# A change to a kernel

A Trainium2 kernel in raw Bass. Each change is traced through the code before it is run; then its result is given, and at the end why.

## The inputs

From the reference program:

~~~python
D_MODEL = 1024
BATCH = 1
SEQ = 256
DEPTH = 1
D_MIX = D_MODEL
LRU_WIDTH = D_MIX // 4
LRU_BLOCKS = 4
LRU_CONV = 4
LRU_C = 8.0
HG_HEADS = 4
HG_DK = 64
HG_DV = 64
HG_CHUNK = 64
ATT_HEADS = 8
ATT_HD = 64
MOBA_BLOCK = 256
MOBA_TOPK = 3
Q_BLOCK = 64
D_FF = 4 * D_MODEL
EPS = 1e-6
NEG = -1e30
TINY = 1e-30
SPLITS = (LRU_WIDTH, LRU_WIDTH,
          HG_HEADS * HG_DK, HG_HEADS * HG_DK, HG_HEADS * HG_DV, HG_HEADS * HG_DV,
          ATT_HEADS * ATT_HD, ATT_HEADS * ATT_HD, ATT_HEADS * ATT_HD)
D_IN = sum(SPLITS)
D_OUT_CAT = LRU_WIDTH + HG_HEADS * HG_DV + ATT_HEADS * ATT_HD
GLA_HEADS = 4
GLA_DK = 128
GLA_DV = 256
GLA_RANK = 16
GLA_TAU = 16.0
GLA_CHUNK = 64
GLA_QK = GLA_HEADS * GLA_DK
GLA_V = GLA_HEADS * GLA_DV
SGU_GROUPS = 8
SGU_CH = D_MODEL // SGU_GROUPS
SGU_W = SGU_GROUPS * SGU_CH
SGU_CHUNK = 128
PEER_HEADS = 8
PEER_NKEYS = 128
PEER_NEXP = PEER_NKEYS * PEER_NKEYS
PEER_DQ = 256
PEER_TOPK = 16
PEER_BLOCK = 128
IN_WIDTH = sum(IN_SIZES)
def setup_inputs(seed=0):
    out = dict(first_inputs(seed))
    for name, value in second_inputs(seed + 1).items():
        if name != "x":
            out[name + "_2"] = value
    return out
def setup_inputs(seed=0):
    import zlib
    import numpy as np
    out = dict(_drawn_inputs(seed))
    spreads = {}
    factors = {'lru_ba': 8.0,
     'lru_bx': 8.0,
     'hg_norm_w': 4.724,
     'lru_out_norm': 2.936,
     'b_ada_2': 4.011,
     'norm1_w_2': 8.0,
     'b_alpha_2': 8.0,
     'gla_norm_w_2': 8.0,
     'sgu_ln_w_2': 8.0,
     'sgu_ln_b_2': 8.0,
     'sgu_b_2': 8.0,
     'norm2_w_2': 8.0,
     'peer_w_q_2': 8.0,
     'peer_keys1_2': 8.0,
     'peer_keys2_2': 8.0,
     'peer_down_2': 8.0,
     'peer_up_2': 8.0,
     'final_norm_w_2': 2.818}
    for name, (base, spread) in spreads.items():
        noise = np.random.default_rng([zlib.crc32(name.encode()), seed]).standard_normal(out[name].shape)
        drawn = base * np.exp(spread * noise) if base else spread * noise
        out[name] = __import__('jax').numpy.asarray(drawn.astype(out[name].dtype))
    for name, factor in factors.items():
        out[name] = (out[name] * factor).astype(out[name].dtype)
    return out
~~~

## The kernel

This version passes the check below. Parts that the changes do not touch are left out, as marked.

~~~python
import concourse.bass as bass
from concourse import mybir
from concourse.alu_op_type import AluOpType as ALU
from contextlib import ExitStack
import numpy as np
F32 = mybir.dt.float32
F32R = mybir.dt.float32r
U32 = mybir.dt.uint32
BF16 = mybir.dt.bfloat16
ACT = mybir.ActivationFunctionType
AX = mybir.AxisListType
P = 128
D = 1024
T = 256
TT = T // P
KC = D // P
EPS = 1e-6
TINY = 1e-30
NEXP_ROWS = 128
R = 4
# ... lines 21 to 28 left out
T_WOUT2 = T_IN2_M + N_IN2_M
T_WQ = T_WOUT2 + N_WOUT2
# ... lines 31 to 33 left out
HALF = N_PEER // 2
# ... lines 35 to 43 left out
    before = GROUPS[:GROUPS.index(group)]
# ... lines 45 to 64 left out
def acc_filled(group, bank):
    before = GROUPS[:GROUPS.index(group)]
    n = sum(4 if g in TRANSPOSES else 3 for g in before) + bank + 1
    if group == "wout" and bank == 2:
        return n + 2
    return n - 1 if group == "mlp_T" and bank < 2 else n
# ... lines 71 to 98 left out
class Steps:
    def __init__(self, eng, sem):
        self.eng, self.sem, self.n = eng, sem, 0
    def __call__(self, ins):
        ins.then_inc(self.sem, 1)
        self.n += 1
        return self.n
    def sync(self):
        self.eng.wait_ge(self.sem, self.n)
def build(nc, x, stream, ada, cols, rows, lru_w, hgmask, causal, alibi, iota, walr, wup, sguw, keys, out):
    ctx = ExitStack()
    with ctx:
# ... lines 111 to 113 left out
        def S(name):
            if name not in sems:
                sems[name] = ctx.enter_context(nc.semaphore(name))
            return sems[name]
        raw = sb("raw", [P, R, 1024])
        whi = sb("whi", [P, R, 1024], F32R)
        wlo = sb("wlo", [P, R, 1024], F32R)
        xhl = sb("xhl", [P, 2, KC, T], F32R)
        xh, xl = xhl[:, 0], xhl[:, 1]
# ... lines 123 to 131 left out
        xres = xs[:, :].rearrange("p (a d) -> p a d", a=TT)
# ... lines 133 to 149 left out
        xn = take(2048, TT, D)
# ... lines 151 to 154 left out
        gate1 = take(1024)
# ... lines 156 to 237 left out
        bank = [ctx.enter_context(nc.psum_tensor(f"bank{i}", [P, 512], F32)) for i in range(8)]
# ... lines 239 to 244 left out
        def c_(name, j=None, n=1):
            a, b = COLS[name]
            return col[:, a:b] if j is None else col[:, a + j:a + j + n]
        def s_(k, n=2):
            return st[:, 2 * k:2 * k + n]
        in2_sq = st[:, 40:44]
        SS = dict(mix=0, lru=1, att=2, mlp=3, fin=4, n1=5, sgm=6, sgv=7, n2=8, last=9, sgs=10, out=10)
# ... lines 252 to 254 left out
        hi_done, lo_done, tile_used = S("hi_done"), S("lo_done"), S("tile_used")
        acc_ready = S("acc_ready")
# ... lines 257 to 259 left out
        def _(sp):
            def tile(slot, row, free):
                if free is not None:
                    sp.wait_ge(lo_done, free)
                sp.dma_start(raw[:, slot, :], stream[bass.ds(row, P), :]).then_inc(raw_full[slot], 16)
            tile(0, 0, None)
            x_halves = x.rearrange("p (a d) -> p a d", a=TT)
            sp.dma_start(xres[:, :, 0:512], x_halves[:, :, 0:512]).then_inc(S("x_in0"), 16)
            sp.dma_start(ident[:, :], iota[:, P:2 * P]).then_inc(S("ident_in"), 16)
            sp.dma_start(col[:, :], cols).then_inc(S("col_in"), 16)
            sp.dma_start(xres[:, :, 512:1024], x_halves[:, :, 512:1024]).then_inc(S("x_in1"), 16)
# ... lines 271 to 276 left out
            sp.dma_start(gate1, rows[:, 5 * D:6 * D].to_broadcast([P, D])).then_inc(S("gate1_b"), 16)
            def ada_tile(n, row=None, free=None):
                if free is None and n >= R:
                    free = n - R + 1
                if free is not None:
                    sp.wait_ge(ada_used, free)
                src = ada[n * P:(n + 1) * P, :] if row is None else ada[bass.ds(row, P), :]
                sp.dma_start(adar[:, n % R, :], src).then_inc(ada_full[n % R], 16)
# ... lines 285 to 324 left out
            for n in range(T_IN2_M + 24, T_WOUT2 + 8):
# ... lines 326 to 334 left out
            for n in range(T_WQ, T_WQ + 8):
                tile(n % R, n * P, n - R + 1)
                if n == T_WQ + 2:
# ... lines 338 to 344 left out
            for n in range(T_WQ + 8, T_WQ + 8 + R):
# ... lines 346 to 350 left out
            with sp.Fori(0, (T_UP + HALF - T_WQ) // R - 1) as i:
                for u in range(R):
                    tile(u, i * (R * P) + (T_WQ + 8 + R + u) * P, i * R + (T_WQ + 8 + u + 1))
# ... lines 354 to 369 left out
        def _(pool):
            def lo(slot, count):
                pool.wait_ge(hi_done, count)
                nc.gpsimd.tensor_tensor(wlo[:, slot, :], raw[:, slot, :], whi[:, slot, :].bitcast(F32),
                                        ALU.subtract).then_inc(lo_done, 1)
# ... lines 375 to 381 left out
            def rs(name, tt=None):
                a = 2 * (RS_AT + SS[name])
                return st[:, a:a + 2] if tt is None else st[:, a + tt:a + tt + 1]
            def root(sem, count, total, dst, scale):
                pool.wait_ge(sem, count)
                own(nc.gpsimd.tensor_scalar(dst, total, scale, EPS, ALU.mult, ALU.add))
# ... lines 388 to 403 left out
            root(S("squares"), squared("att"), s_(SS["att"]), rs("att"), 1.0 / 512)
            los(T_WOUT + R + 2, T_IN2_F + R - 1)
            for tt in range(TT):
                pool.wait_ge(S("both_sq"), tt + 1)
                nc.gpsimd.tensor_tensor(rs("n1", tt), rs("n1", tt), neghalf[:, 0:1], ALU.pow).then_inc(S("roots"), 1)
            root(S("squares"), squared("fin"), s_(SS["fin"]), rs("fin"), 1.0 / D)
            pool.wait_ge(S("in2_left"), 2)
            los(T_IN2_F + R - 1, T_IN2_M + 8 + R - 1)
            lo((T_IN2_M + 11) % R, T_IN2_M + 12)
            root(S("squares"), squared("sgv"), s_(SS["sgv"]), rs("sgv"), 1.0 / D)
            los(T_IN2_M + 12, T_IN2_M + 40 + R - 1)
            root(S("gla_ss"), 8, gss, grs, 1.0 / 256)
            los(T_IN2_M + 40 + R - 1, T_WQ + 1)
# ... lines 417 to 424 stand in the diff
            nc.gpsimd.tensor_tensor(rs("n2", 1), rs("n2", 1), neghalf[:, 0:1], ALU.pow).then_inc(S("roots"), 1)
            pool.wait_ge(S("wq_right"), 1)
            pool.wait_ge(S("wq_left"), 1)
            los(T_WQ + 1, T_END)
            for tt in range(TT):
                part, dst = s_(SS["last"])[:, tt:tt + 1], rs("out", tt)
                pool.wait_ge(S("last_sq"), 2 * tt + 1)
                own(nc.gpsimd.tensor_scalar(part, in2_sq[:, 2 * tt:2 * tt + 1], 1.0 / D, EPS, ALU.mult, ALU.add))
                pool.wait_ge(S("last_sq"), 2 * tt + 2)
                own.sync()
                own(nc.gpsimd.tensor_scalar(dst, in2_sq[:, 2 * tt + 1:2 * tt + 2], 1.0 / D, part, ALU.mult, ALU.add))
                own.sync()
                nc.gpsimd.tensor_tensor(dst, dst, neghalf[:, 0:1], ALU.pow).then_inc(S("roots"), 1)
        @block.scalar
        def _(act):
            def hi(slot, group, used):
                act.wait_ge(raw_full[slot], group * 16 + 16)
                if used is not None:
                    act.wait_ge(tile_used, used)
                nc.scalar.activation(whi[:, slot, :], raw[:, slot, :], ACT.Copy).then_inc(hi_done, 1)
# ... lines 445 to 456 left out
            def sums(src, tt, n, scratch, dst, done):
                nc.scalar.activation(scratch[:, tt, 0:n], src, ACT.Square, accum_out=dst[:, tt:tt + 1])\
# ... lines 459 to 461 left out
            def upper_among(group, gains, banks):
                for b in banks:
                    act.wait_ge(acc_ready, acc_filled(group, b))
                    for j in range(2):
                        k = 2 * b + j
                        last = nc.scalar.activation(xh[:, k, :], bank[T_BANKS[b]][:, j * T:(j + 1) * T], ACT.Copy,
                                                    scale=gains[:, k:k + 1])
                    last.then_inc(S("turned_hi"), 1)
            def upper(group, gains=None, first=0, banks=range(4)):
                for b in banks:
                    act.wait_ge(acc_ready, acc_filled(group, b))
                    if gains is None:
                        last = nc.scalar.activation(xh[:, 2 * b:2 * b + 2, :],
                                                    bank[first + b][:, :].rearrange("p (a t) -> p a t", a=2), ACT.Copy)
                    else:
                        for k, src in halves(b):
                            last = nc.scalar.activation(xh[:, k, :], src, ACT.Copy, scale=gains[:, k:k + 1])
                    last.then_inc(S("turned_hi"), 1)
            def upper_shifted(group, gains, shifts, n_affine, at):
                for pair in range(2):
                    act.wait_ge(acc_ready, acc_filled(group, 2 * pair + 1))
                    for k, src in halves(2 * pair + 1, at):
                        own(nc.scalar.activation(src, src, ACT.Identity, scale=gains[:, k:k + 1], bias=shifts[:, k:k + 1]))
                    act.wait_ge(S("affine"), n_affine + pair + 1)
                    own.sync()
                    for b in (2 * pair, 2 * pair + 1):
                        nc.scalar.activation(xh[:, 2 * b:2 * b + 2, :],
# ... lines 489 to 492 left out
            upper("mix_T", c_("mix"), banks=(0, 1))
            hi(1, 0, None)
            upper("mix_T", c_("mix"), banks=(2, 3))
            act.wait_ge(S("x_in0"), 16)
            act.wait_ge(S("x_in1"), 16)
            for tt in range(TT):
                sums(xres[:, tt, :], tt, D, xn, s_(SS["mix"]), S("squares"))
# ... lines 500 to 511 left out
            nc.scalar.activation(bank[1][:, :].rearrange("p (a b) -> p a b", a=2), zF[:, 2:4, :], ACT.Square)\
# ... lines 513 to 543 left out
            nc.scalar.activation(bank[0][:, :].rearrange("p (a b) -> p a b", a=2), lb_, ACT.Square)\
# ... lines 545 to 552 left out
            def head_exp(h):
# ... lines 554 to 556 left out
                for tt, (a, b) in enumerate(((0, 128), (128, 384))):
                    last = nc.scalar.activation(pp[:, h % 2, a:b], sc[:, h % 2, a:b], ACT.Exp,
                                                bias=nmx[:, 2 * h + tt:2 * h + tt + 1], scale=-1.0,
                                                accum_out=psm[:, 2 * h + tt:2 * h + tt + 1])
# ... lines 561 to 566 left out
            def y_upper(b):
                act.wait_ge(acc_ready, acc_filled("y_T", b))
                for j in range(2):
                    k = 2 * b + j
                    last = nc.scalar.activation(xh[:, k, :], bank[Y_BANKS[b]][:, j * T:(j + 1) * T], ACT.Copy,
# ... lines 572 to 593 left out
            act.wait_ge(tile_used, T_WOUT)
# ... lines 595 to 604 left out
            for tt in range(TT):
                act.wait_ge(S("att_y"), tt + 1)
                act.wait_ge(S("squares"), squared("lru"))
                sums(y[:, tt, 512:1024], tt, 512, xn, s_(SS["att"]), S("squares"))
# ... lines 609 to 613 left out
            sums(xres[:, 0, :], 0, D, xn, s_(SS["mlp"]), S("squares"))
# ... lines 615 to 617 left out
            sums(xres[:, 1, :], 1, D, xn, s_(SS["mlp"]), S("squares"))
            upper_of(T_FFN + 3, T_FFN + R)
            def unit(slot, used, n):
                act.wait_ge(tile_used, used)
                u_, w_ = bank[4 + slot][:, 0:T], bank[4 + slot][:, T:2 * T]
                nc.scalar.activation(u_, u_, ACT.Relu).then_inc(S("ffn_relu"), 1)
                act.wait_ge(S("ffn_relu"), n)
                nc.scalar.activation(uh[:, slot, :], u_, ACT.Square)
                nc.scalar.activation(w_, u_, ACT.Square).then_inc(S("ffn_act"), 1)
            def units(base, count):
                def his_of(i, n0):
                    for n in (base + 3 + n0 * 2, base + 4 + n0 * 2):
                        hi(n % R, i + n // R if i is not None else n // R,
                           i * R + (n + 1 - R) if i is not None else n + 1 - R)
# ... lines 632 to 642 left out
            for tt in range(TT):
                act.wait_ge(S("x2_done"), 2 * tt + 2)
                sums(xres[:, tt, :], tt, D, over_xg, s_(SS["fin"]), S("squares"))
                for b in (2 * tt, 2 * tt + 1):
                    act.wait_ge(S("x2_weighted"), b + 1)
                    nc.scalar.activation(over_z[:, b * 512:(b + 1) * 512], bank[b][:, :], ACT.Square,
                                         accum_out=in2_sq[:, b:b + 1]).then_inc(S("in2_sq"), 1)
            for tt in range(TT):
                act.wait_ge(S("in2_sq"), 2 * tt + 2)
                act.wait_ge(S("roots"), rooted(f"in2{tt}"))
                nc.scalar.activation(xn[:, tt, 512:1024], bank[2 * tt + 1][:, :], ACT.Copy, scale=rs("n1", tt))\
# ... lines 654 to 657 left out
            def read_out(group, tiles_end, dst, func, sum_to=None):
                for b in range(4):
                    if b < 3:
                        act.wait_ge(acc_ready, acc_filled(group, b))
                    else:
                        act.wait_ge(tile_used, tiles_end)
                    extra = {} if sum_to is None else dict(accum_out=sum_to[:, b:b + 1])
# ... lines 665 to 683 left out
            for tt in range(TT):
                nc.scalar.activation(xn[:, tt, :], msv[:, tt, :], ACT.Square, bias=s_(SS["sgm"])[:, tt:tt + 1],
                                     accum_out=s_(SS["sgv"])[:, tt:tt + 1]).then_inc(S("squares"), 1)
# ... lines 687 to 723 left out
            nc.scalar.activation(xn, mr, ACT.Sigmoid).then_inc(S("r_sig"), 1)
# ... lines 725 to 728 left out
            for tt in range(TT):
                for h in range(4):
                    nc.scalar.activation(xn[:, tt, h * T:(h + 1) * T],
                                         bank[4 + 2 * tt + h // 2][:, (h % 2) * T:(h % 2 + 1) * T], ACT.Square,
                                         accum_out=gss[:, 4 * tt + h:4 * tt + h + 1]).then_inc(S("gla_ss"), 1)
            def merged_upper(b):
                tt, ks = b // 2, slice(4 * (b % 2), 4 * (b % 2) + 4)
                act.wait_ge(acc_ready, acc_filled("merged_T", b))
                nc.scalar.activation(xh[:, ks, tt * P:(tt + 1) * P], bank[4 + b][:, :].rearrange("p (a t) -> p a t", a=4),
                                     ACT.Copy).then_inc(S("turned_hi"), 1)
            upper_of(T_IN2_M + 40 + 3, T_WOUT2 + 2)
            for b in range(3):
                act.wait_ge(acc_ready, acc_filled("m_gb", b))
                nc.scalar.activation(bank[b][:, :], bank[b][:, :], ACT.Sigmoid).then_inc(S("gb_out"), 1)
            merged_upper(0)
            upper_of(T_WOUT2 + 2, T_WOUT2 + 3)
            act.wait_ge(tile_used, T_IN2_M + 48)
            nc.scalar.activation(bank[3][:, :], bank[3][:, :], ACT.Sigmoid).then_inc(S("gb_out"), 1)
            merged_upper(1)
            upper_of(T_WOUT2 + 3, T_WOUT2 + 4)
            merged_upper(2)
            merged_upper(3)
            upper_of(T_WOUT2 + 4, T_WQ)
            upper_of(T_WQ, T_WQ + 1)
# ... lines 753 to 764 stand in the diff
            act.wait_ge(S("gain_set"), 2)
            upper_shifted("wq_T", gain[:, 8:16], mod[:, 16:24], 2, range(4))
            upper_of(T_WQ + 2, T_WQ + R)
            his(T_WQ + R, T_PEER + R)
            act.wait_ge(S("spilled"), 32)
            def expert_units(c, i):
                k = i * R if i is not None else 0
                if c < HALF:
                    act.wait_ge(tile_used, k + (T_PEER + c + 1))
                else:
                    act.wait_ge(S("expert_sum"), k + (c - HALF + 1))
                dst = arena[:, c * T:(c + 1) * T] if i is None else arena[:, bass.ds(i * (R * T) + c * T, T)]
                src = bank[(4 if c < HALF else 1) + c % 2][:, 0:T]
                nc.scalar.activation(dst, src, ACT.Gelu).then_inc(S("expert_act"), 1)
                n = T_PEER + c + R
                hi(n % R, (i + n // R) if i is not None else n // R, k + (n + 1 - R))
# ... lines 781 to 800 left out
            def expert_upper(c, i, ahead=True):
                k = i * R if i is not None else 0
                if not (c < R and i is None):
                    act.wait_ge(tile_used, k + (T_UP + c + 1 - R))
                if not (c == 0 and i is None):
                    act.wait_ge(S("u_lo"), k + c)
                src = arena[:, c * T:(c + 1) * T] if i is None else arena[:, bass.ds(i * (R * T) + c * T, T)]
                nc.scalar.activation(xh[:, c % R, :], src, ACT.Copy)
                nc.scalar.activation(bank[5][:, 0:T], src, ACT.Copy).then_inc(S("u_hi"), 1)
                n = T_UP + c + 2
                if ahead and n >= T_UP + R:
                    hi(n % R, (i + n // R) if i is not None else n // R, k + (n + 1 - R))
            act.wait_ge(tile_used, T_UP)
# ... lines 814 to 825 left out
            for b in range(4):
                act.wait_ge(S("x4_done"), b + 1)
                at = (b // 2, slice((b % 2) * 512, (b % 2 + 1) * 512))
                nc.scalar.activation(last_sq[:, at[0], at[1]], xres[:, at[0], at[1]], ACT.Square,
                                     accum_out=in2_sq[:, b:b + 1]).then_inc(S("last_sq"), 1)
# ... lines 831 to 840 left out
        def _(pe):
            def f_tile(slot, count, dst, turned=None, ks=range(KC)):
                pe.wait_ge(lo_done, count)
                for k in ks:
                    if turned and k % 2 == 0:
                        pe.wait_ge(S("turned_lo"), turn(turned, 4, k // 2 + 1))
                    h_, l_ = whi[:, slot, k * P:(k + 1) * P], wlo[:, slot, k * P:(k + 1) * P]
                    nc.tensor.matmul(dst, h_, xh[:, k, :], start=(k == 0), stop=False)
                    nc.tensor.matmul(dst, h_, xl[:, k, :], start=False, stop=False)
                    last = nc.tensor.matmul(dst, l_, xh[:, k, :], start=False, stop=(k == KC - 1))
                if KC - 1 in ks:
                    last.then_inc(tile_used, 1)
            def first_two(base, turned, between):
                for ks in (range(KC // 2), range(KC // 2, KC)):
# ... lines 855 to 858 left out
            def f_tile_wide(slot, count, dst, turned=None):
                pe.wait_ge(lo_done, count)
                for k in range(KC):
                    if turned and k % 2 == 0:
                        pe.wait_ge(S("turned_lo"), turn(turned, 4, k // 2 + 1))
                    h_, l_ = whi[:, slot, k * P:(k + 1) * P], wlo[:, slot, k * P:(k + 1) * P]
                    if k < KC - 1:
                        nc.tensor.matmul(dst, h_, xhl[:, :, k, :], start=(k == 0), stop=False)
                        nc.tensor.matmul(dst[:, 0:T], l_, xh[:, k, :], start=False, stop=False)
                    else:
                        nc.tensor.matmul(dst[:, 0:T], l_, xh[:, k, :], start=False, stop=False)
                        nc.tensor.matmul(dst, h_, xhl[:, :, k, :], start=False, stop=True).then_inc(tile_used, 1)
            def m_tile(slot, count, ah, al, group=None, start=False, final=False, banks=range(4),
                       used=True):
                pe.wait_ge(lo_done, count)
                start = start or group is not None
                for b in banks:
                    tt, half = b // 2, b % 2
                    cs = slice(half * 512, (half + 1) * 512)
                    ts = slice(tt * P, (tt + 1) * P)
                    if group is not None:
                        name, n = acc_freed(group, b)
                        pe.wait_ge(S(name), n)
                    nc.tensor.matmul(bank[b][:, :], ah[:, ts], whi[:, slot, cs], start=start, stop=False)
                    nc.tensor.matmul(bank[b][:, :], ah[:, ts], wlo[:, slot, cs], start=False, stop=False)
                    last = nc.tensor.matmul(bank[b][:, :], al[:, ts], whi[:, slot, cs], start=False, stop=final)
                    if used and b == banks[-1]:
                        last.then_inc(tile_used, 1)
                    elif final:
                        last.then_inc(acc_ready, 1)
            def m_group(a, group, turned=None, before=lambda k: None, within={}):
                for k in range(KC):
# ... lines 891 to 893 left out
                    def part(**kw):
                        m_tile((a + k) % R, a + k + 1, xh[:, k, :], xl[:, k, :], group if k == 0 else None,
                               final=(k == KC - 1), **kw)
                    if k in within:
                        part(banks=(0, 1), used=False)
                        within[k]()
                        part(banks=(2, 3))
                    else:
                        part()
            def m_group_by_banks(a, group, late, turned=None, before=lambda k: None, within={}, ahead=lambda b, k: None,
                                 order=range(4)):
                def tile(k, **kw):
                    m_tile((a + k) % R, a + k + 1, xh[:, k, :], xl[:, k, :], final=(k == KC - 1), **kw)
                for k in range(KC - late):
# ... lines 908 to 911 left out
                    if k in within:
                        tile(k, banks=(0, 1), used=False, **kw)
                        within[k]()
                        tile(k, banks=(2, 3), **kw)
                    else:
                        tile(k, **kw)
                for b in order:
                    for k in range(KC - late, KC):
# ... lines 920 to 922 left out
                        tile(k, banks=(b,), used=b == 3)
            def turn_of(group, src, ready, tt, bs):
                for b in bs:
# ... lines 926 to 930 left out
                    for j in range(2):
                        k = 2 * b + j
                        last = nc.tensor.transpose(bank[turn_bank(group, b)][:, j * T + tt * P:j * T + (tt + 1) * P],
                                                   src[:, tt, k * P:(k + 1) * P], ident[:, :])
                    if tt:
                        last.then_inc(acc_ready, 1)
            def transposes(group, name, src, first=0, tts=range(TT)):
                for tt in tts:
                    pe.wait_ge(S("wq_left" if tt else "wq_first"), 1)
                    for b in range(4):
# ... lines 941 to 945 left out
                        for j in range(2):
                            k = 2 * b + j
                            last = nc.tensor.transpose(bank[first + b][:, j * T + tt * P:j * T + (tt + 1) * P],
                                                       src[:, tt, k * P:(k + 1) * P], ident[:, :])
                        if tt:
                            last.then_inc(acc_ready, 1)
            def keep_warm(n, dst):
                for _ in range(n):
                    nc.tensor.matmul(dst, uh[:, 0, 0:P], uh[:, :, :].rearrange("p a t -> p (a t)"), start=True, stop=True)
# ... lines 955 to 960 left out
            for b in range(4):
# ... lines 962 to 964 left out
                for tt in range(TT):
                    for j in range(2):
                        k = 2 * b + j
                        last = nc.tensor.transpose(bank[b][:, j * T + tt * P:j * T + (tt + 1) * P],
                                                   xres[:, tt, k * P:(k + 1) * P], ident[:, :])
                last.then_inc(acc_ready, 1)
# ... lines 971 to 1090 left out
            def y_turn(b):
# ... lines 1092 to 1099 left out
                last.then_inc(acc_ready, 1)
# ... lines 1101 to 1148 left out
            def x1_turn_first(b, k):
                if (b, k) in ((1, KC - 2), (1, KC - 1)):
                    turn_of("mlp_T", xres, "x1_done", k - (KC - 2), (0, 1))
            m_group_by_banks(T_WOUT, "wout", 2, "y", before=late_heads, within={3: att_turn}, ahead=x1_turn_first,
                             order=X1_ORDER)
            def x1_turn(n):
                if n == 0:
                    for tt in range(TT):
                        turn_of("mlp_T", xres, "x1_done", tt, (2, 3))
# ... lines 1158 to 1161 left out
            def pairs(base, count, group, name, name_of_turn):
                def m_of(slot, count_, u, ready, **kw):
                    pe.wait_ge(S(name + "_lo"), ready)
                    m_tile(slot, count_, uh[:, u, :], ul[:, u, :], **kw)
# ... lines 1166 to 1178 left out
                def last_m(u, banks):
                    n = base + 2 * u + (2 if u < count - 1 else 1)
                    m_of(n % R, n + 1, u % 2, u + 1, final=(u == count - 1), banks=banks, used=banks[-1] == 3)
# ... lines 1182 to 1188 left out
            for g in range(2, 8):
                ada_columns(g, 64)
                if g in (3, 5):
                    keep_warm(1, bank[6][:, :])
            for tt in range(TT):
                for b in range(4):
# ... lines 1195 to 1198 left out
                    for j in range(2):
                        k = 2 * b + j
                        last = nc.tensor.transpose(bank[IN2_BANKS[b]][:, j * T + tt * P:j * T + (tt + 1) * P],
                                                   xn[:, tt, k * P:(k + 1) * P], ident[:, :])
                    if tt:
                        last.then_inc(acc_ready, 1)
            ada_row(8)
            keep_warm(6, bank[3][:, :])
# ... lines 1207 to 1214 left out
            def low_rank(n):
# ... lines 1216 to 1219 left out
                for k in range(KC):
                    last = nc.tensor.matmul(bank[6][0:32, :], wal_hl[:, k, :],
                                            xhl[:, :, k, :], start=(k == 0), stop=(k == KC - 1))
# ... lines 1223 to 1266 left out
                                                start=False, stop=True)
            last.then_inc(S("gla_o"), 1)
            def merged_turn(b):
                pe.wait_ge(S("merged_out"), b + 1)
                if b == 0:
                    name, n = acc_freed("merged_T", b)
                    pe.wait_ge(S(name), n)
                for j in range(4):
                    k = 4 * (b % 2) + j
                    last = nc.tensor.transpose(bank[4 + b][:, j * P:(j + 1) * P], go[:, b // 2, k * P:(k + 1) * P],
                                               ident[:, :])
                last.then_inc(acc_ready, 1)
# ... lines 1279 to 1288 stand in the diff
            wout2_part(1, (0, 1))
            merged_turn(2)
            wout2_part(2, (0, 1))
# ... lines 1292 to 1308 stand in the diff
                pe.wait_ge(S("pq_out"), n - 1)
                f_tile_wide((T_WQ + n) % R, T_WQ + n + 1, bank[4 + n % 2][:, :])
            with pe.Fori(0, N_WQ // R - 1) as i:
                for u in range(R):
                    pe.wait_ge(S("pq_out"), i * R + (R + u - 1))
                    f_tile_wide(u, i * R + (T_WQ + R + u + 1), bank[4 + u % 2][:, :])
            pe.wait_ge(S("keys_in"), 16)
            for q in range(8):
                if q < 4:
                    pe.wait_ge(S("pq_out"), 4 * q + 4)
                if q >= 4:
                    pe.wait_ge(S("sc_out"), q - 3)
                for j in range(4):
# ... lines 1322 to 1326 left out
            def expert_f(c, i):
                k = i * R if i is not None else 0
                if i is not None or c >= 2:
                    pe.wait_ge(S("expert_act"), k + (c - 1))
                f_tile(c % R, k + (T_PEER + c + 1), bank[4 + c % 2][:, 0:T])
            def weights8(j, i):
                pe.wait_ge(S("onehot"), (i * 12 if i is not None else 0) + (2 * j + 2))
                pe.wait_ge(S("weighted"), (i * 6 if i is not None else 0) + max(2, j + 1))
                for t_ in range(8):
                    slot = (2 * j + t_ // 4) % 3
                    for part in range(3):
                        last = nc.tensor.matmul(bank[6 + j % 2][:, t_ * HALF:(t_ + 1) * HALF], oneB[slot][:, t_ % 4, :],
                                                oneA[:, slot, part, t_ % 4, :], start=(part == 0), stop=(part == 2))
# ... lines 1340 to 1347 left out
            for j, src in enumerate((t1f, t2f, tg)):
                for tt in range(TT):
                    last = nc.tensor.transpose(bank[6 + j // 2][:, (j % 2) * T + tt * P:(j % 2) * T + (tt + 1) * P],
                                               src[:, 8 * tt:8 * tt + 8, :], ident[:, :])
# ... lines 1352 to 1355 left out
            def expert_f_wide(c, i):
                k = i * 12 if i is not None else 0
# ... lines 1358 to 1368 left out
            def expert_m(c, i, per=R, **kw):
                k = i * per if i is not None else 0
                pe.wait_ge(S("u_lo"), k + (c + 1))
                m_tile(c % R, k + (T_UP + c + 1), xh[:, c % R, :], xl[:, c % R, :], **kw)
            weights8(HALF // 2, None)
            pe.wait_ge(S("u_lo"), 2)
            for b, (name, n) in ((3, ("u_lo", 2)), (0, ("counts_moved", 1)), (1, ("expert_act", N_PEER - 1)),
                                 (2, ("expert_act", N_PEER))):
                pe.wait_ge(S(name), n)
                m_tile(0, T_UP + 1, uh[:, 0, :], ul[:, 0, :], start=True, banks=(b,), used=b == 2)
# ... lines 1379 to 1391 left out
            for b in range(4):
                for c in range(N_PEER - R + 1, N_PEER):
                    expert_m(c, None, final=(c == N_PEER - 1), banks=(b,), used=b == 3)
        @block.vector
        def _(v):
# ... lines 1397 to 1402 left out
            def turned(name, gains, first=0, banks=range(4), at=range(8)):
                for b in banks:
                    v.wait_ge(S("turned_hi"), turn(name, 4, b + 1))
                    if gains is None:
                        last = ttt(xl[:, 2 * b:2 * b + 2, :], bank[at[first + b]][:, :].rearrange("p (a t) -> p a t", a=2),
                                   xh[:, 2 * b:2 * b + 2, :].bitcast(F32), ALU.subtract)
                    else:
                        for j in range(2):
                            k = 2 * b + j
                            last = stt(xl[:, k, :], bank[b][:, j * T:(j + 1) * T], gains[:, k:k + 1],
                                       xh[:, k, :].bitcast(F32), ALU.mult, ALU.subtract)
                    last.then_inc(S("turned_lo"), 1)
            def turned_shifted(group, name, gains, shifts, at):
                for b in (0, 2):
                    v.wait_ge(acc_ready, acc_filled(group, b))
                    for j in range(2):
                        k = 2 * b + j
                        src = bank[at[b]][:, j * T:(j + 1) * T]
                        last = tsc(src, src, gains[:, k:k + 1], shifts[:, k:k + 1], ALU.mult, ALU.add)
                    last.then_inc(S("affine"), 1)
                turned(name, None, at=at)
            def turned_among(name, gains, banks):
                for b in banks:
                    v.wait_ge(S("turned_hi"), turn(name, 4, b + 1))
                    for j in range(2):
                        k = 2 * b + j
                        last = stt(xl[:, k, :], bank[T_BANKS[b]][:, j * T:(j + 1) * T], gains[:, k:k + 1],
                                   xh[:, k, :].bitcast(F32), ALU.mult, ALU.subtract)
                    last.then_inc(S("turned_lo"), 1)
            def ada_tile(n):
# ... lines 1433 to 1444 left out
                for j in range(2):
                    k = 2 * m + j
                    src = w_[:, j * 512:(j + 1) * 512]
                    if k == 0:
                        ins = tsc(acc_, src, sil[:, 0:1], None, ALU.mult)
                    else:
                        ins = stt(ada_sum(g) if k == KC - 1 else acc_, src, sil[:, k:k + 1], acc_, ALU.mult, ALU.add)
                    if j:
                        ins.then_inc(ada_used, 1)
                    else:
                        own(ins)
# ... lines 1456 to 1461 left out
            def filled(group, b, tiles_end):
                if b < 3:
                    v.wait_ge(acc_ready, acc_filled(group, b))
                else:
                    v.wait_ge(tile_used, tiles_end)
# ... lines 1467 to 1472 left out
            def in_f(n):
                v.wait_ge(tile_used, n + 1 if n < N_IN_F else T_IN_QK + n - N_IN_F + 1)
                k = F_ORDER[n]
                d_, src = zF[:, k, :], bank[4 + n % 2][:, 0:T]
                stt(d_, src, 0.125 if k in (8, 9, 10, 11) else 1.0, mix_r, ALU.mult, ALU.mult)\
                    .then_inc(S("in_f"), 1)
            def chunks(a, n, dst, done):
                with v.Fori(0, n // 2) as i:
                    for u in range(2):
                        v.wait_ge(tile_used, i * 2 + (a + u + 1))
                        d_ = dst[:, bass.ds(i * 2 + u, 1), :]
                        src = bank[4 + u][:, :].rearrange("p (a b t) -> p a t b", a=1, b=2)
                        nc.vector.tensor_reduce(d_, src, AX.X, ALU.add).then_inc(done, 1)
# ... lines 1486 to 1500 left out
            def totals(h):
                even_odd = lambda t_: t_.rearrange("p (a two) -> p a two", two=2)
                src, copy_ = even_odd(tot(h)), even_odd(tot_copy(h))
                for dst in (tot(2 * h), tot_copy(2 * h)):
                    own(ttt(dst.unsqueeze(2), src[:, :, 0:1], copy_[:, :, 1:2], ALU.mult))
# ... lines 1506 to 1556 left out
            def level_acc(n):
                for odd in range(2):
# ... lines 1559 to 1561 left out
                    src = bank[4 + odd][:, :].rearrange("p (a b) -> p a b", a=4)
                    dst = att[:, 4 * odd:4 * odd + 4, :]
                    mk = msk[:, min(n, 5):min(n, 5) + 1, :].bitcast(U32).to_broadcast([P, 4, P])
                    if n:
                        nc.vector.copy_predicated(dst, mk, src).then_inc(S("h_acc"), 1)
# ... lines 1567 to 1631 left out
            for c in range(2):
                cs = slice(c * T, (c + 1) * T)
# ... lines 1634 to 1701 left out
            own(tsc(inv, s_(SS["mlp"]), 1.0 / D, EPS, ALU.mult, ALU.add)); own.sync()
            own(nc.vector.reciprocal(inv, inv)); own.sync()
            for i in range(N_FFN):
                v.wait_ge(S("ffn_act"), i + 1)
                if i >= 2:
                    v.wait_ge(tile_used, T_FFN + 2 * i - 1)
# ... lines 1708 to 1713 left out
            for half in range(2):
                own(nc.vector.tensor_copy(bank[4 + half][:, :], tmp[:, half * 512:(half + 1) * 512]))
            own.sync()
            both, small = s_(SS["sgm"]), s_(SS["sgv"])
            def x2_add(tt):
                for b in (2 * tt, 2 * tt + 1):
                    filled("ffn", b, T_IN2_F)
# ... lines 1721 to 1725 left out
            def both_squares(tt):
                v.wait_ge(S("squares"), squared("fin", tt + 1))
                own(tsc(small[:, tt:tt + 1], s_(SS["fin"])[:, tt:tt + 1], EPS / D, EPS * EPS, ALU.mult, ALU.add))
                v.wait_ge(S("in2_sq"), 2 * tt + 2)
                own(ttt(both[:, tt:tt + 1], in2_sq[:, 2 * tt:2 * tt + 1], in2_sq[:, 2 * tt + 1:2 * tt + 2], ALU.add))
# ... lines 1731 to 1733 left out
            def left_half(tt):
                v.wait_ge(S("roots"), rooted(f"in2{tt}"))
                tsc(xn[:, tt, 0:512], bank[2 * tt][:, :], rs("n1", tt), None, ALU.mult).then_inc(S("in2_left"), 1)
# ... lines 1737 to 1750 left out
            def fin_scale(tt):
                stt(xres[:, tt, :], xres[:, tt, :], rs("fin", tt), tmp, ALU.mult, ALU.mult).then_inc(S("fin_done"), 1)
            def in2_f(n):
                v.wait_ge(tile_used, T_IN2_F + n + 1)
# ... lines 1755 to 1762 left out
            for g in (8, 9):
                gate_row(g, gate1, "gate1_b").then_inc(S("gate1_done"), 1)
# ... lines 1765 to 1781 left out
            def read_out(group, tiles_end, dst, done):
                for b in range(4):
                    filled(group, b, tiles_end)
# ... lines 1785 to 1797 left out
            for tt in range(TT):
                v.wait_ge(S("squares"), squared("sgv", tt + 1))
                for b in range(2):
                    cs = slice(b * 512, (b + 1) * 512)
                    v.wait_ge(S("rw_copied"), b + 1)
                    own(stt(msv[:, tt, cs], msv[:, tt, cs], s_(SS["sgm"])[:, tt:tt + 1], bank[4 + b][:, :],
# ... lines 1804 to 1806 left out
            for tt in range(TT):
                for b in range(2):
                    cs = slice(b * 512, (b + 1) * 512)
                    v.wait_ge(S("rw_copied"), b + 3)
                    last = stt(msv[:, tt, cs], msv[:, tt, cs], rs("sgv", tt), bank[6 + b][:, :], ALU.mult, ALU.add)
# ... lines 1812 to 1818 left out
            for p in range(2):
                for j in range(2 * TT):
                    ts = slice(j * P, (j + 1) * P)
# ... lines 1822 to 1852 left out
            for tt in range(TT):
                for g in range(8):
                    if g % 4 == 0:
                        v.wait_ge(S("sgu_mm"), 2 * tt + g // 4 + 1)
                    cs = slice(g * P, (g + 1) * P)
                    last = stt(msu[:, tt, cs], bank[4 + 2 * tt + g // 4][:, (g % 4) * P:(g % 4 + 1) * P],
                               c_("sgb", g), msu[:, tt, cs], ALU.add, ALU.mult)
# ... lines 1860 to 1873 left out
            ttt(mr, mr, xn, ALU.mult).then_inc(S("r_gated"), 1)
# ... lines 1875 to 1889 left out
            def merge(b):
                tt, cs = b // 2, slice((b % 2) * 512, (b % 2 + 1) * 512)
                v.wait_ge(S("gb_out"), b + 1)
                own(ttt(bank[b][:, :], bank[b][:, :], msu[:, tt, cs], ALU.mult)); own.sync()
                ttt(go[:, tt, cs], go[:, tt, cs], bank[b][:, :], ALU.add).then_inc(S("merged_out"), 1)
            def merged_lower(b):
                tt, ks = b // 2, slice(4 * (b % 2), 4 * (b % 2) + 4)
                at = slice(tt * P, (tt + 1) * P)
                v.wait_ge(S("turned_hi"), turn("merged", 4, b + 1))
                ttt(xl[:, ks, at], bank[4 + b][:, :].rearrange("p (a t) -> p a t", a=4), xh[:, ks, at].bitcast(F32),
                    ALU.subtract).then_inc(S("turned_lo"), 1)
            merge(0)
            merge(1)
            merged_lower(0)
            merge(2)
            merged_lower(1)
# ... lines 1906 to 1921 stand in the diff
            turned_shifted("wq_T", "wq", gain[:, 8:16], mod[:, 16:24], range(4))
            for g in (10, 11):
                gate_row(g, gate2, "gate2_b").then_inc(S("gate2_done"), 1)
            chunks(T_WQ, 16, pq, S("pq_out"))
            for q in range(8):
                v.wait_ge(S("sc_mm"), q + 1)
                nc.vector.tensor_copy(scs[:, 4 * q:4 * q + 4, :], bank[q % 4][:, :].rearrange("p (a b) -> p a b", a=4))\
                    .then_inc(S("sc_out"), 1)
            LOWEST = -3.0e38
            def best16(vals, work, top_v, top_i, lists):
                for n in lists:
                    own(nc.vector.max(top_v[:, n, 0:8], vals[:, n, :]))
                own.sync()
# ... lines 1935 to 1965 left out
            for tt in range(TT):
                ls = slice(8 * tt, 8 * tt + 8)
                e4 = eqs.rearrange("p (l k) n -> p l k n", l=8)
                for l in range(0, 8, 2):
                    hits = [bank[j][:, 0:8 * NPAIR].rearrange("p (k n) -> p k n", n=NPAIR) for j in range(4)]
                    for j in range(4):
                        ks = slice(8 * (j % 2), 8 * (j % 2) + 8)
# ... lines 1973 to 1975 left out
                    for j in range(4):
                        ks = slice(8 * (j % 2), 8 * (j % 2) + 8)
# ... lines 1978 to 1999 left out
            def iota_into(b, src):
                own(nc.vector.tensor_copy(bank[b][:, 0:P], src)); own.sync()
            def tokens(n, q, i):
                return slice(n * q, n * q + n) if i is None else bass.ds(i * 48 + n * q, n)
            def onehots(half, q, i):
                g = HALF * half + q
                k = (0 if i is None else i * 12) + g
                if g >= 3:
                    v.wait_ge(S("weights_made"), (0 if i is None else i * 6) + ((g - 3) // 2 + 1))
                ts, slot = tokens(4, q, i), g % 3
# ... lines 2010 to 2012 left out
                own_bank = bank[4 if half and q >= 2 else 0]
                counts = own_bank[:, 0:P].unsqueeze(1)
                same = own_bank[:, P:P + 4 * HALF].rearrange("p (t n) -> p t n", t=4)
                ttt(same, bc(0, HALF), counts[:, :, HALF * half:HALF * (half + 1)].to_broadcast([P, 4, HALF]),
                    ALU.is_equal).then_inc(S("same"), 1)
                ttt(oneB[slot], bc(1, P), counts.to_broadcast([P, 4, P]), ALU.is_equal)
                v.wait_ge(S("same"), k + 1)
                ttt(oneA[:, slot], same.unsqueeze(1).to_broadcast([P, 3, 4, HALF]),
                    picks[:, 2:5, ts].unsqueeze(3).to_broadcast([P, 3, 4, HALF]), ALU.mult).then_inc(S("onehot"), 1)
            def weigh(half, j, i):
                n = HALF // 2 * half + j
                v.wait_ge(S("weights_made"), (0 if i is None else i * 6) + (n + 1))
                dst = units3[:, HALF * half:HALF * (half + 1), tokens(8, j, i)]
                ttt(dst, dst, bank[6 + n % 2][:, :].rearrange("p (t n) -> p n t", t=8), ALU.mult)\
                    .then_inc(S("weighted"), 1)
            def lower(c, i, per=R):
                k = 0 if i is None else i * per
                v.wait_ge(S("u_hi"), k + (c + 1))
                ttt(xl[:, c % R, :], bank[5][:, 0:T], xh[:, c % R, :].bitcast(F32), ALU.subtract)\
                    .then_inc(S("u_lo"), 1)
            def summed(c, i):
                k = 0 if i is None else i * 12
                v.wait_ge(tile_used, k + (T_PEER + HALF + c + 1))
# ... lines 2036 to 2039 left out
            def onehots_next(half, q, i):
                if q < HALF:
                    onehots(half, q, i)
                elif half == 0:
# ... lines 2044 to 2073 left out
            for half, pair in ((0, down_pair), (1, up_pair)):
                if half:
# ... lines 2076 to 2087 left out
            for b in range(4):
                filled("peer", b, T_END)
                tt, cs = b // 2, slice((b % 2) * 512, (b % 2 + 1) * 512)
                own(ttt(bank[b][:, :], bank[b][:, :], fin_g[:, cs], ALU.mult)); own.sync()
                ttt(xres[:, tt, cs], xres[:, tt, cs], bank[b][:, :], ALU.add).then_inc(S("x4_done"), 1)
                v.wait_ge(S("x4_done"), b + 1)
                ttt(fin_t[:, tt, cs], xres[:, tt, cs], fin_w[:, cs], ALU.mult).then_inc(S("fin_weighted"), 1)
# ... lines 2095 to 2097 left out
def f_tiles(w):
    n = w.shape[1] // P
    return w.reshape(KC, P, n, P).transpose(2, 1, 0, 3).reshape(n, P, D)
# ... lines 2101 to 2107 left out
def kernel(**inputs):
# ... lines 2109 to 2116 left out
    tiles += list(np.concatenate([w_in[:, 1024:1536], w_in[:, 2560:3072]], 1).reshape(KC, P, D))
    tiles += in_f[N_IN_F:]
    tiles += list(a["w_out"][0].reshape(KC, P, D))
    tiles += interleave(f_tiles(a["w_ff1"][0]), a["w_ff2"][0].reshape(N_FFN, P, D))
    tiles += list(f_tiles(np.concatenate([q2, k2], 1)))
    for w in (sv, su, v2, r2, ga, gb):
        tiles += list(w.reshape(KC, P, D))
    tiles += list(a["w_out_2"][0].reshape(KC, P, D))
# ... lines 2125 to 2171 left out
~~~

## The check

Each version is built for the chip and then run in the instruction-level simulator with its race detector on. The run must end, and the outputs must be finite and agree with the reference within bounds. A version can fail by a data race, a semaphore race, a deadlock, NaN or inf, wrong values, a read of memory that it has not written, or a refusal by the build. The simulator fills memory that was never written with NaN and refuses most reads of bytes that still belong to an earlier tile.

## Change 1, to the kernel above

~~~diff
--- before.py
+++ after.py
@@ -417,8 +417,11 @@
             root(S("squares"), squared("wq", 1), s_(SS["n2"])[:, 0:1], rs("n2", 0), 1.0 / D)
             part = s_(SS["n2"])[:, 1:2]
             pool.wait_ge(S("wq_sq"), 1)
-            own(nc.gpsimd.tensor_scalar(part, in2_sq[:, 2:3], 1.0 / D, EPS, ALU.mult, ALU.add))
+            own(nc.gpsimd.tensor_scalar(part, in2_sq[:, 1:2], 1.0 / D, EPS, ALU.mult, ALU.add))
             pool.wait_ge(S("wq_sq"), 2)
+            own.sync()
+            own(nc.gpsimd.tensor_scalar(part, in2_sq[:, 2:3], 1.0 / D, part, ALU.mult, ALU.add))
+            pool.wait_ge(S("wq_sq"), 3)
             own.sync()
             own(nc.gpsimd.tensor_scalar(rs("n2", 1), in2_sq[:, 3:4], 1.0 / D, part, ALU.mult, ALU.add))
             own.sync()
@@ -753,12 +756,11 @@
             act.wait_ge(S("x3_done"), 2)
             sums(xres[:, 0, :], 0, D, xn, s_(SS["n2"]), S("squares"))
             upper_of(T_WQ + 1, T_WQ + 2)
-            for b in (2, 3):
-                act.wait_ge(S("x3_done"), b + 1)
-                half = slice((b % 2) * 512, (b % 2 + 1) * 512)
-                nc.scalar.activation(xn[:, 1, half], xres[:, 1, half], ACT.Square, accum_out=in2_sq[:, b:b + 1])\
+            for n, (a, b) in enumerate(((0, 512), (512, 768), (768, 1024))):
+                act.wait_ge(S("x3_done"), 3 + n)
+                nc.scalar.activation(xn[:, 1, a:b], xres[:, 1, a:b], ACT.Square, accum_out=in2_sq[:, 1 + n:2 + n])\
                     .then_inc(S("wq_sq"), 1)
-            act.wait_ge(S("wq_sq"), 2)
+            act.wait_ge(S("wq_sq"), 3)
             act.wait_ge(S("roots"), rooted("wq1"))
             nc.scalar.activation(xn[:, 1, 512:1024], xres[:, 1, 512:1024], ACT.Copy, scale=rs("n2", 1))\
                 .then_inc(S("wq_right"), 1)
@@ -1279,10 +1281,10 @@
             def merged_turn_first(b, k):
                 if (b, k) == (3, KC - 1):
                     merged_turn(0)
-            def wout2_part(k, banks):
+            def wout2_part(k, banks, used=None, final=False):
                 pe.wait_ge(S("turned_lo"), turn("merged", 4, 2 * (banks[-1] // 2) + k // 4 + 1))
                 m_tile((T_WOUT2 + k) % R, T_WOUT2 + k + 1, xh[:, k, :], xl[:, k, :], "wout2" if k == 0 else None,
-                       final=(k == KC - 1), banks=banks, used=banks[-1] == 3)
+                       final=final or k == KC - 1, banks=banks, used=banks[-1] == 3 if used is None else used)
             m_group_by_banks(T_IN2_M + 40, "m_gb", 2, ahead=merged_turn_first)
             merged_turn(1)
             wout2_part(0, (0, 1))
@@ -1292,17 +1294,33 @@
             merged_turn(3)
             for k in range(3):
                 wout2_part(k, (2, 3))
-            for k in range(3, KC - 2):
+            for k in range(3, KC - 4):
                 wout2_part(k, range(4))
-            for b in range(4):
-                for k in range(KC - 2, KC):
-                    wout2_part(k, (b,))
+            wout2_part(KC - 4, range(3), used=False)
+            wout2_part(KC - 4, (3,), final=True)
+            def wout2_columns(k, half):
+                slot = (T_WOUT2 + k) % R
+                pe.wait_ge(lo_done, T_WOUT2 + k + 1)
+                dst, cs = bank[4 + half][:, 0:T], slice(512 + half * T, 512 + (half + 1) * T)
+                nc.tensor.matmul(dst, xh[:, k, P:T], whi[:, slot, cs], start=(k == KC - 3), stop=False)
+                nc.tensor.matmul(dst, xh[:, k, P:T], wlo[:, slot, cs], start=False, stop=False)
+                ins = nc.tensor.matmul(dst, xl[:, k, P:T], whi[:, slot, cs], start=False, stop=(k == KC - 1))
+                if half:
+                    ins.then_inc(tile_used, 1)
+                elif k == KC - 1:
+                    ins.then_inc(S("left_filled"), 1)
+            for b in range(3):
+                for k in range(KC - 3, KC):
+                    wout2_part(k, (b,), used=False)
+            for half in range(2):
+                for k in range(KC - 3, KC):
+                    wout2_columns(k, half)
             for g in (10, 11):
                 ada_row(g)
             transposes("wq_T", "wq", xn, tts=(0,))
-            keep_warm(4, bank[5][:, :])
+            keep_warm(4, bank[6][:, :])
             transposes("wq_T", "wq", xn, tts=(1,))
-            keep_warm(8, bank[5][:, :])
+            keep_warm(8, bank[6][:, :])
             for n in range(2):
                 f_tile_wide((T_WQ + n) % R, T_WQ + n + 1, bank[4 + n][:, :], None if n else "wq")
             for n in range(2, R):
@@ -1906,16 +1924,26 @@
             merge(3)
             merged_lower(2)
             merged_lower(3)
-            for b in range(4):
-                filled("wout2", b, T_WQ)
-                own(ttt(bank[b][:, :], bank[b][:, :], gate1[:, (b % 2) * 512:(b % 2 + 1) * 512], ALU.mult))
-                own.sync()
-                xv = xres[:, b // 2, (b % 2) * 512:(b % 2 + 1) * 512]
-                ttt(xv, xv, bank[b][:, :], ALU.add).then_inc(S("x3_done"), 1)
+            def x3_add(src, tt, cs):
+                own(ttt(src, src, gate1[:, cs], ALU.mult)); own.sync()
+                return ttt(xres[:, tt, cs], xres[:, tt, cs], src, ALU.add)
+            v.wait_ge(tile_used, T_WQ - 3)
+            own(x3_add(bank[3][:, :], 1, slice(512, 1024)))
+            for b in range(3):
+                v.wait_ge(acc_ready, acc_filled("wout2", b))
+                x3_add(bank[b][:, :], b // 2, slice((b % 2) * 512, (b % 2 + 1) * 512)).then_inc(S("x3_done"), 1)
+            for half in range(2):
+                if half:
+                    v.wait_ge(tile_used, T_WQ)
+                else:
+                    v.wait_ge(S("left_filled"), 1)
+                    own.sync()
+                cs = slice(512 + half * T, 512 + (half + 1) * T)
+                x3_add(bank[4 + half][:, 0:T], 1, cs).then_inc(S("x3_done"), 1)
             v.wait_ge(S("squares"), squared("wq", 1))
             v.wait_ge(S("roots"), rooted("wq0"))
             tsc(xn[:, 0, :], xres[:, 0, :], rs("n2", 0), None, ALU.mult).then_inc(S("wq_first"), 1)
-            v.wait_ge(S("wq_sq"), 2)
+            v.wait_ge(S("wq_sq"), 3)
             v.wait_ge(S("roots"), rooted("wq1"))
             tsc(xn[:, 1, 0:512], xres[:, 1, 0:512], rs("n2", 1), None, ALU.mult).then_inc(S("wq_left"), 1)
             v.wait_ge(S("gain_set"), 2)
~~~

### Trace

1. Hunks in order.
 - Pool: three partial squares `in2_sq[:, 1:2]`, `[:, 2:3]`, `[:, 3:4]` instead of two; waits on `wq_sq` 1, 2, 3.
 - ACT: squares over columns 0:512, 512:768, 768:1024 of `xres[:, 1]`; waits on `x3_done` 3, 4, 5.
 - PE `wout2_part`: gains `used` and `final`.
 - PE tail: bank 3 closes after tile k=4; banks 0 to 2 take k=5..7; new `wout2_columns` puts k=5..7 of bank 3's outputs into `bank[4 + half][:, 0:T]`; new semaphore `left_filled`; both `keep_warm` calls move from bank 5 to bank 6.
 - DVE: `x3_add`, bank 3 first, then banks 0 to 2, then banks 4 and 5; `x3_done` reaches 5.

2. Pool chain. The first op writes `part`. After `wq_sq` 2 comes `own.sync()`, then `part = in2_sq[2]/D + part`, a [P,1] in-place op. After `wq_sq` 3 and another `own.sync()` it goes into `rs("n2", 1)`. EPS is added once. Each read of `part` stands behind a sync. Operands are SBUF, legal for Pool.

3. ACT pieces. n=0 waits `x3_done` 3, n=1 waits 4, n=2 waits 5, and they write `in2_sq` columns 1, 2, 3. DVE's increments are banks 0, 1, 2 (1, 2, 3), left half (4), right half (5). Bank 2 is `xres[:, 1, 0:512]`, so the pieces match. `sums(xres[:, 0, :]...)` waits for 2, which is banks 0 and 1. These agree.

4. `tile_used` count. k=0,1,2 increment in the `(2, 3)` calls. k=3 is the only trip of `range(3, KC - 4)` and increments at bank 3. k=4: `range(3), used=False` gives none, and `(3,), final=True` has `used` true, so it takes `tile_used`, not `acc_ready`. k=5,6,7 increment once each in `if half:`. That is eight, ending at T_WQ. DVE's wait `T_WQ - 3` means k=4 finished in bank 3.

5. `acc_ready` count. For b=0,1,2, k=7 has `final` true and `used=False`, giving one increment each, in bank order. `acc_filled` counts three for a group outside TRANSPOSES. Later groups keep their counts.

6. Could slots deadlock? Tiles 5, 6, 7 stay held and tile 4's slot is freed at T_WQ-3, which is what tile T_WQ needs. Tile T_WQ+1 needs T_WQ-2, given by k=5 in half 1; nothing before that on PE waits for ACT's later work. `los(T_IN2_M + 40 + R - 1, T_WQ + 1)` on Pool covers tiles 5 to 7. No cycle appears.

7. Are banks 4 and 5 free for the columns? They held merged transposes. `wout2_part(4, range(3))` waits `turn("merged", 4, 2*1 + 1 + 1)`, the fourth `merged_lower`, whose `turned_hi` waits cover ACT's reads. Every read of banks 4 to 7 by that group is done. `start=(k == KC - 3)` opens each bank with a fresh group, bank 4 closing before bank 5 opens.

8. Arithmetic. `xh[:, k, P:T]` is tt=1, `cs` is 512:768 then 768:1024, output [128, 256]. Bank 3 holds k=0..4 and the columns k=5..7; both are multiplied by gate1 and added to `xres`. `own.sync()` in half 0 orders the bank 3 add before the second add on the same bytes. Each op takes one PSUM input, within the rule the Trainium skill gives for VectorE.

9. Banks 0 to 3 are reused by the `wq_T` transposes behind `wq_first`. DVE issues that after all five adds and after waits on squares and roots; bank 3's add is also behind the half 0 `own.sync()`. Lines 941 to 945 are left out, but this wait stands.

10. `keep_warm` now writes `bank[6][:, :]` with `start=True`. Its width is `uh[:, :, :]` flattened, two slots of T, so 512 fp32: the whole 2 KiB bank, all 128 partitions. Who owns bank 6 there? Just before, PE runs `for g in (10, 11): ada_row(g)`. The body of `ada_row` is left out, so its bank must be derived from the printed users.

11. The row results are consumed by `gate_row(g, gate2, "gate2_b")` for g=10, 11 on DVE, after `turned_shifted("wq_T", ...)`. By name and pairing, `ada_row` fills what `gate_row` adds to the broadcast bias. TensorE writes only PSUM. The gate is [P, D], `rows[...].to_broadcast([P, D])`, and DVE has no cross-partition path, so each g needs 512 fp32 on 128 partitions: one full bank each, two banks for two rows.

12. Which banks can hold them until `gate_row`? Not 0 to 3: the `wq_T` transposes fill all 512 columns of each before `turned_shifted` can finish. Not 4 or 5: `f_tile_wide` n=0 and n=1 overwrite them fully, waiting only for `lo_done` and `turned_lo`, which DVE raises before it issues `gate_row`. One shared bank fails too: the second row would have to wait for the first `gate_row`, which follows transposes that PE has not reached. Banks 6 and 7 remain, one row in each. The old warmup target, bank 5, was clear of both.

13. Is another reader possible between `ada_row` and the warmups? ACT's printed lines from `x3_done` to `upper_shifted` read no such row, DVE's printed lines before `turned_shifted` call no `gate_row`, and Pool cannot read PSUM. So the row in bank 6 is still live when `keep_warm(4, bank[6])` runs.

14. Ordering. The first warmup precedes the tt=1 transposes, whose `acc_ready` increments reach DVE through `turned_shifted`; it overwrites the row. `keep_warm(8, bank[6][:, :])` comes after the last of those increments, carries none itself, and the next visible PE increment is `tile_used` in `f_tile_wide` n=0. DVE waits for that in `chunks`, after `gate_row`. So eight PE writes to bank 6 and DVE's read of it have no printed order. The Trainium skill's PSUM page states that a TensorE write and a VectorE read of one bank and quadrant at once collide.

15. Weighing. Counts, sums and waits of the split itself hold. The fault is the warmup bank: its second run races with `gate_row`, and its first run destroys one half of gate2. The race should be reported before the final comparison could show wrong values. The remaining doubt is the unprinted bodies of `ada_row` and `gate_row`; elimination from printed lines points to banks 6 and 7. The forecast is a data race on bank 6, with wrong values behind it.

Verdict before the run: it fails with a data race (chance of passing: 24 in 100).

### Result

The version failed with a data race.

~~~text
PsumBankConflict: PSUM bank conflict (core 0): DVE READ(bank6) and the earlier PE WRITE(bank6) both use PSUM bank 6, partitions 0-31, and nothing orders them: the earlier instruction is PE instruction #2927 and engine DVE is only synchronized with PE instructions through #2919.
Prior Instruction I-4512 :  PE Matmult out=[dt.float32@bank6_set:[[512, 128], [1, 512]]] in=[dt.float32r@uh_set:[[512, 128], [1, 512]], dt.float32r@uh_set:[[512, 128], [1, 128]]] start_tensor_calc=True stop_tensor_calc=True tile_size=(128, 128) tile_position=(0, 0) 
Current Instruction I-7307 : DVE TensorTensor wait:S[gate2_b]>=16 out=[dt.float32@arena_set+6272:[[32768, 128], [1, 512]]] in=[dt.float32@bank6_set:[[512, 128], [1, 512]], dt.float32@arena_set+6272:[[32768, 128], [1, 512]]] op=AluOpType.add  update:S[gate2_done]++1
~~~

## Trying a fix

Step 14 found it: PE #2927 is likely a `keep_warm(8, bank[6][:, :])` matmul, and the DVE add waiting for `gate2_b` is `gate_row`'s read. Both warmups need a bank without live data: bank 5, whose last `x3_add` read precedes `wq_first`.

~~~diff
--- before.py
+++ after.py
@@ -1319,7 +1319,7 @@
                 ada_row(g)
             transposes("wq_T", "wq", xn, tts=(0,))
-            keep_warm(4, bank[6][:, :])
+            keep_warm(4, bank[5][:, :])
             transposes("wq_T", "wq", xn, tts=(1,))
-            keep_warm(8, bank[6][:, :])
+            keep_warm(8, bank[5][:, :])
             for n in range(2):
                 f_tile_wide((T_WQ + n) % R, T_WQ + n + 1, bank[4 + n][:, :], None if n else "wq")
~~~

The warmups no longer touch the row that `gate_row` reads. Bank 5 now holds the right columns, but PE waits for `wq_first`, which DVE raises after its last `x3_add`, and `f_tile_wide` n=1 reopens the bank with `start=True` later on PE. No count changes. What remains is a value fault or a later race that the stopped run hid; the trace's counts and sums make that unlikely. Chance of passing: 88 in 100.

The patched version passed the check.

The run confirms that no conflict on bank 6 is left and that the outputs agree with the reference; the patched version was not run on a chip. The patch cures both the unordered writes and the overwritten row, by giving the warmups a bank without live data. It adds no wait and gives up only the move of the warmups to bank 6; the column split stays. No other printed place needs mending.

## Why change 1 failed

The rule is the PSUM page's: a TensorE write and a VectorE read of one bank and quadrant at once are an error with bad data, so an order is needed. Before the change the warmups wrote bank 5, which held no row for `gate_row`. A chip would be harmed: besides a possible collision, the first four warmups, with `start=True`, destroy the row, an order fixed by the code.

The trace in hindsight. The forecast was right, and step 14 decided it. Steps 10 to 12 inferred the row's bank by elimination, as the bodies of `ada_row` and `gate_row` are left out; the result confirms bank 6, but not bank 7.

Step 9 is false in "after all five adds": `x3_add` runs six times (bank 3, banks 0 to 2, two halves), and five is the count of `x3_done`. Step 13 is false as worded in "before `turned_shifted` call no `gate_row`": the loop over g = 8, 9 calls it earlier for `gate1`; none is for g = 10 or 11. Step 11 is too broad in "DVE has no cross-partition path": VectorE has a shuffle and a transpose of 32×32 blocks. The `TensorTensor` of the message works lane by lane, with 512 columns on 128 partitions, so the step's size of one full bank holds for the row that it reads.

The overwritten row of step 14 was not shown by the failing run, which stopped at the race.

To carry over. When filler matmuls are moved to another PSUM bank, find what that bank holds until its last reader, and run the fillers before that data is written, or behind that read by a wait, or in a bank that is free then; an increment on the transposes before the fillers does not order them against the reader, and a reader that waits for a later increment avoids the race but reads the filler's data.
